# A change to a kernel

A Trainium2 kernel in raw Bass. Each change is traced through the code before it is run; then its result is given, and at the end why.

## The inputs

From the reference program:

~~~python
D_MODEL = 1024
BATCH = 1
SEQ = 512
DEPTH = 2
GRID_W = 64
CTX_LEN = 256
N_HEADS_TOTAL = 16
HEAD_DIM = D_MODEL // N_HEADS_TOTAL
N_HEADS_A = 4
N_KV_A = 2
N_HEADS_B = 4
DIFF_DIM = HEAD_DIM // 2
N_HEADS_C = 4
N_KV_C = 2
N_HEADS_D = 4
MIX_WIDTH = (N_HEADS_A + N_HEADS_B + N_HEADS_C + N_HEADS_D) * HEAD_DIM
Q_BLOCK = 128
WINDOW = 128
NA_ROWS = 8
NA_COLS = 16
ROPE_BASE = 10000.0
N_EXPERTS = 16
D_EXPERT = 1024
CAPACITY_FACTOR = 2
EPS = 1e-6
NEG_INF = -1e30
PROJ_WIDTHS = (
    N_HEADS_A * HEAD_DIM, N_KV_A * HEAD_DIM, N_KV_A * HEAD_DIM,
    N_HEADS_B * HEAD_DIM, N_HEADS_B * HEAD_DIM, N_HEADS_B * HEAD_DIM,
    N_HEADS_C * HEAD_DIM, N_KV_C * HEAD_DIM, N_KV_C * HEAD_DIM,
    N_HEADS_D * HEAD_DIM, N_HEADS_D * HEAD_DIM, N_HEADS_D * HEAD_DIM,
)
PROJ_DIM = sum(PROJ_WIDTHS)
SPLIT_POINTS = tuple(int(s) for s in np.cumsum(PROJ_WIDTHS)[:-1])
kernel_name = 'hybrid_dit_parallel_heads_ec_moe'
_drawn_inputs = setup_inputs
def setup_inputs(seed: int = 0) -> dict:
    key = jax.random.key(seed)
    ks = jax.random.split(key, 26)
    f32 = jnp.float32
    nrm = lambda k, shape, s: jax.random.normal(k, shape, f32) * s
    return {
        'x': nrm(ks[0], (BATCH, SEQ, D_MODEL), 1.0),
        'c': nrm(ks[1], (BATCH, D_MODEL), 1.0),
        'ctx': nrm(ks[2], (BATCH, CTX_LEN, D_MODEL), 1.0),
        'c_ctx': nrm(ks[3], (D_MODEL,), 1.0),
        'w_ada': nrm(ks[4], (DEPTH, D_MODEL, 6 * D_MODEL), 0.5 * D_MODEL ** -0.5),
        'b_ada': nrm(ks[5], (DEPTH, 6 * D_MODEL), 0.02),
        'g_pre_mix': 1.0 + nrm(ks[6], (DEPTH, D_MODEL), 0.05),
        'g_post_mix': 1.0 + nrm(ks[7], (DEPTH, D_MODEL), 0.05),
        'g_pre_ffn': 1.0 + nrm(ks[8], (DEPTH, D_MODEL), 0.05),
        'g_post_ffn': 1.0 + nrm(ks[9], (DEPTH, D_MODEL), 0.05),
        'w_in': nrm(ks[10], (DEPTH, D_MODEL, PROJ_DIM), D_MODEL ** -0.5),
        'w_out': nrm(ks[11], (DEPTH, MIX_WIDTH, D_MODEL), MIX_WIDTH ** -0.5),
        'q_gain_a': 1.0 + nrm(ks[12], (DEPTH, HEAD_DIM), 0.05),
        'k_gain_a': 1.0 + nrm(ks[13], (DEPTH, HEAD_DIM), 0.05),
        'lam_q1': nrm(ks[14], (DEPTH, DIFF_DIM), 0.1),
        'lam_k1': nrm(ks[15], (DEPTH, DIFF_DIM), 0.1),
        'lam_q2': nrm(ks[16], (DEPTH, DIFF_DIM), 0.1),
        'lam_k2': nrm(ks[17], (DEPTH, DIFF_DIM), 0.1),
        'subln_gain_b': 1.0 + nrm(ks[18], (DEPTH, HEAD_DIM), 0.05),
        'sink_c': nrm(ks[19], (DEPTH, N_HEADS_C), 0.5),
        'rpb_d': nrm(ks[20], (DEPTH, N_HEADS_D, 2 * NA_ROWS - 1, 2 * NA_COLS - 1), 0.5),
        'w_router': nrm(ks[21], (DEPTH, D_MODEL, N_EXPERTS), D_MODEL ** -0.5),
        'w_gate': nrm(ks[22], (DEPTH, N_EXPERTS, D_MODEL, D_EXPERT), D_MODEL ** -0.5),
        'w_up': nrm(ks[23], (DEPTH, N_EXPERTS, D_MODEL, D_EXPERT), D_MODEL ** -0.5),
        'w_down': nrm(ks[24], (DEPTH, N_EXPERTS, D_EXPERT, D_MODEL), D_EXPERT ** -0.5),
    }
def setup_inputs(seed=0):
    import zlib
    import numpy as np
    out = dict(_drawn_inputs(seed))
    spreads = {}
    factors = {'q_gain_a': 4.196, 'k_gain_a': 5.514, 'sink_c': 8.0}
    for name, (base, spread) in spreads.items():
        noise = np.random.default_rng([zlib.crc32(name.encode()), seed]).standard_normal(out[name].shape)
        drawn = base * np.exp(spread * noise) if base else spread * noise
        out[name] = jnp.asarray(drawn.astype(out[name].dtype))
    for name, factor in factors.items():
        out[name] = (out[name] * factor).astype(out[name].dtype)
    return out
~~~

## The kernel

This version passes the check below. Parts that the changes do not touch are left out, as marked.

~~~python
from contextlib import ExitStack
import math
import numpy as np
import concourse.bass as bass
from concourse import mybir
F32 = mybir.dt.float32
F32R = mybir.dt.float32r
U32 = mybir.dt.uint32
ALU = mybir.AluOpType
ACT = mybir.ActivationFunctionType
AX_X = mybir.AxisListType.X
P = 128
D = 1024
KC = D // P
SEQ, CTX = 512, 256
NT, NC = (SEQ + CTX) // P, CTX // P
DEPTH = 2
HD = 64
GRID_W = 64
PROJ = 2560
NE = 16
CAP_X, CAP_C = 2 * SEQ // NE, 2 * CTX // NE
EPS = 1e-6
NEG = -1e30
SCALE = HD ** -0.5
SCALE_B = (HD // 2) ** -0.5
INV_SCALE = 1.0 / SCALE
KiB = 256
GROUPS = [
    [("qa", 0, 256, 0), ("ka", 256, 128, 0), ("v", 384, 128, 0)],
    [("qb", 0, 256, 256), ("kb", 256, 256, 128)],
    [("v", 0, 256, 128), ("qc", 256, 256, 512)],
    [("kc", 0, 128, 384), ("v", 128, 128, 384), ("qd", 256, 256, 768)],
    [("kd", 0, 256, 512), ("v", 256, 256, 512)],
]
KV_SPAN = [(256, 512), (256, 512), (0, 256), (0, 256), (0, 512)]
def lam_init(l):
    return 0.8 - 0.6 * math.exp(-0.3 * l)
def rope_table():
    t = np.arange(SEQ)
    parts = []
    for dim in (HD, HD // 2):
        n = dim // 4
        inv = (np.float32(10000.0) ** (-np.arange(n, dtype=np.float32) / np.float32(n))).astype(np.float32)
        rows = (t // GRID_W).astype(np.float32)
        cols = (t % GRID_W).astype(np.float32)
        ang = np.concatenate([rows[:, None] * inv, cols[:, None] * inv], axis=-1).astype(np.float32)
        cos, sin = np.cos(ang), np.sin(ang)
        parts += [np.repeat(cos, 2, axis=1), np.stack([-sin, sin], axis=-1).reshape(SEQ, dim)]
    return np.concatenate(parts, axis=1).astype(np.float32)
def attention_plan():
    entries, scores, values, steps = [], [], [], []
    turned = 0
    def turn(l, t, x):
        nonlocal turned
        entries.append(dict(turn=True, l=l, t=t, mixer="ABCD"[x], x=x, no=turned, slot=len(entries),
                            before=len(scores)))
        turned += 1
        part.append(entries[-1])
    for l in range(DEPTH):
        part = []
        tiles = range(0 if l < DEPTH - 1 else NC, NT)
        order = [(t, x) for t in tiles for x in range(4)]
        turn(l, *order[0])
        for at, (t, x) in enumerate(order):
            i = t - NC
            mixer, no = "ABCD"[x], turned - 1
            for h in range(4):
                for c in range(2 if mixer == "B" else 1):
                    u = dict(turn=False, l=l, t=t, i=i, mixer=mixer, h=h, c=c, k=len(scores), slot=len(entries),
                             q=no)
                    if i < 0:
                        u["segs"], u["vt"] = [(0, 0, 256)], [0, 1]
                    elif mixer == "C":
                        first, n = max(i - 1, 0), 3 if 0 < i < NT - NC - 1 else 2
                        u["segs"] = [(0, 0, 256), (256, CTX + P * first, 256)]
                        if n == 3:
                            u["segs"].append((512, CTX + P * (first + 2), P))
                        u["vt"] = [0, 1] + [NC + first + j for j in range(n)]
                        u["left"] = i > 0
                        u["right"] = i < NT - NC - 1
                    else:
                        u["segs"], u["vt"] = [(0, 0, 512), (512, 512, 256)], list(range(NT))
                    u["nk"] = len(u["vt"]) * P
                    u["kv"] = (0, 2, 6, 8)[x] + (h // 2 if mixer in "AC" else h)
                    u["ocol"] = 256 * x + HD * h
                    scores.append(u)
                    entries.append(u)
                    part.append(u)
                    if mixer != "B" or c == 1:
                        u["m"] = len(values)
                        values.append(u)
                    if (h, c) == (1, 0) and at + 1 < len(order):
                        turn(l, *order[at + 1])
        steps.append(part)
    wide = diffs = 0
    for v in values:
        wide += v["nk"] > 512
        v["wide"] = wide
        diffs += v["mixer"] == "B"
        v["diffs"] = diffs
    out = []
    for l, part in enumerate(steps):
        rows = [dict(entry=u, turn=[], pv=[]) for u in part] + [dict(entry=None, turn=[], pv=[]) for _ in range(4)]
        base = part[0]["slot"]
        for v in values:
            if v["l"] == l:
                lag = 3 if v["mixer"] == "B" else 2
                rows[v["slot"] - base + lag]["turn"].append(v)
                rows[v["slot"] - base + lag + 1]["pv"].append(v)
        for no, row in enumerate(rows):
            row["no"] = no
        out.append(rows)
    return entries, scores, values, out
ENTRIES, SCORES, VALUES, STEPS = attention_plan()
TURNS = [e for e in ENTRIES if e["turn"]]
def _counts():
    raw_read, done = [], 0
    for l in range(DEPTH):
        for t in range(NT):
            for g in range(5):
                reads = not (g == 2 and l == DEPTH - 1 and t < NC)
                done += reads
                raw_read.append(done if reads else 0)
    p_last = []
    for u in SCORES:
        k = u["k"] - 4
        p_last.append(0 if k < 0 else min(v["m"] for v in VALUES if v["k"] >= k) + 1)
    sinks, done = [], 0
    for u in SCORES:
        done += u["mixer"] == "C"
        sinks.append(done)
    return raw_read, p_last, sinks
RAW_READ, P_LAST, SINKS = _counts()
ADA_ORDER = [q for i in range(8) for q in (8 + 2 * i, 9 + 2 * i, i)]
ROW_TILES = [(l, t) for l in range(DEPTH) for t in range(0 if l < DEPTH - 1 else NC, NT)]
LAYER_ROWS = [[n for n, (l, _) in enumerate(ROW_TILES) if l == k] for k in range(DEPTH)]
LAYER_SCORES = [[u["k"] for u in SCORES if u["l"] == k] for k in range(DEPTH)]
LAYER_VALUES = [[v["m"] for v in VALUES if v["l"] == k] for k in range(DEPTH)]
def hybrid_dit(nc, I, out, xn_dram, y_dram, rp_dram):
    with ExitStack() as ctx:
        def sb(name, shape, dt=F32):
            return ctx.enter_context(nc.sbuf_tensor(name, shape, dt))
        def sem(name):
            return ctx.enter_context(nc.semaphore(name))
        X = sb("X", [P, NT, D])
        ident = sb("ident", [P, P])
        ones = sb("ones", [P, P])
        bandL = sb("bandL", [P, P])
        bandR = sb("bandR", [P, P])
        colmask = sb("colmask", [P, GRID_W])
        rope = sb("rope", [P, NT - NC, 192])
        modcol = sb("modcol", [P, DEPTH, 48, 2])
        gcol = sb("gcol", [P, KC, 8])
        mscale = sb("mscale", [P, DEPTH, 2, 2, KC])
        gate = sb("gate", [P, DEPTH, 2, 2, KC])
        cT = sb("cT", [P, KC, 2])
        qkgain = sb("qkgain", [P, DEPTH, 2, HD])
        subgain = sb("subgain", [P, DEPTH, HD])
        sink8 = sb("sink8", [P, DEPTH, 4])
        nsink8 = sb("nsink8", [P, DEPTH, 4])
        lamv = sb("lamv", [P, DEPTH, 4, 32])
        lamp = sb("lamp", [P, DEPTH, 2, 32])
        lams = sb("lams", [P, DEPTH, 2])
        nlam = sb("nlam", [P, DEPTH])
        halfneg = sb("halfneg", [P, 8])
        st = sb("st", [P, 64])
        wr = sb("wr", [P, KC, NE])
        arena = sb("arena", [P, 170 * KiB])
        base = nc.lookup_mloc(arena).addr
        def at(kib, shape, parts=P, rounded=None):
            n = int(np.prod(shape))
            if rounded:
                v = nc.alloc_sbuf_tensor_at(rounded, [P, n], F32R, offset=base + int(kib * 1024))[0:parts, 0:n]
            else:
                v = arena[0:parts, int(kib * KiB):int(kib * KiB) + n]
            if len(shape) > 1:
                names = "abcd"[:len(shape)]
                v = v.rearrange(f"p ({' '.join(names)}) -> p {' '.join(names)}",
                                **{x: s for x, s in zip(names[1:], shape[1:])})
            return v
        ada_ring = [at(80 + 16 * s, [KC, 512]) for s in range(3)]
        ada_row = [at(128 + 2 * s, [512], parts=2) for s in range(4)]
        crow, crow2 = at(0, [D], parts=2), at(4, [D], parts=2)
        grow = at(8, [D], parts=8)
        win = [at(16 * g, [KC, 512]) for g in range(5)]
        Qrows = at(80, [NT, D])
        Krows = at(104, [NT, 768])
        V = at(122, [NT, 768])
        xn = at(140, [D])
        hT = [at(144 + 4 * s, [KC, P]) for s in range(2)]
        raw = [at(152 + 2 * s, [512]) for s in range(2)]
        tmp = [at(156, [384]), at(158, [256]), at(159, [256])]
        ada_piece = [at(160 + 4 * s, [4, 256]) for s in range(2)]
        ada_acc = [[at(100 + 2 * s + k, [256]) for k in range(2)] for s in range(2)]
        ada_bias = at(121, [P], parts=48)
        rpbT = at(0, [4, 14, GRID_W])
        Kst = at(14, [12, NT * P], rounded="Kst")
        Qst = [at(50 + 4 * s, [2, 4, P], rounded=f"Qst{s}") for s in range(2)]
        Qd_r = [at(58 + 4 * s, [2, 512], rounded=f"Qd{s}") for s in range(2)]
        Qd = [v.bitcast(F32) for v in Qd_r]
        Kd_r = [at(66 + 6 * s, [12, P], rounded=f"Kd{s}") for s in range(2)]
        Kd = [v.bitcast(F32) for v in Kd_r]
        wout = [at(x, [D]) for x in (104, 108, 112, 116, 66, 70, 74, 0)]
        Ost = Qrows
        Pb = [at(140 + 3 * s, [768]) for s in range(4)]
        PT = [at(152 + 3 * s, [768]) for s in range(2)]
        rp = at(169.5, [P], parts=60)
        OT = [at(140 + 4 * s, [KC, P]) for s in range(2)]
        junk = at(148, [D])
        upd = at(152, [D])
        diag = [at(152, [KC, P]), at(96, [KC, P])]
        GB = [at(160, [2, D]), at(104, [2, D])]
        RING = 6
        SLOT = (1, 2, 3, 0, 4, 5)
        unit = [at(16 * s, [4096]) for s in range(RING)]
        PIECES = 4
        w_hi, w_lo = ([at(96 + 8 * s + 4 * k, [2, 512], rounded=f"w_{'hl'[k]}{s}") for s in range(PIECES)] for k in range(2))
        xe = [at(128 + 4 * s, [D], parts=96) for s in range(2)]
        xeT = at(136, [KC, 96])
        xeT_hi, xeT_lo = ([at(139 + 6 * s + 3 * k, [KC, 96], rounded=f"xeT_{'hl'[k]}{s}") for s in range(2)] for k in range(2))
        hs = at(151, [D], parts=96)
        hsT = at(155, [KC, 96])
        sg = at(158, [2, 512], parts=96)
        ysc = [at(162 + 4 * s, [D], parts=96) for s in range(2)]
        affT = at(136, [NT * P], parts=NE)
        aff_rest = {0: at(139, [CTX], parts=NE), CTX: at(164, [SEQ], parts=NE)}
        fxn = [at(128 + 4 * s, [D]) for s in range(2)]
        fhT = [at(120 + 4 * s, [KC, P]) for s in range(2)]
        yrow = [at(128 + 4 * s, [D]) for s in range(2)]
        yupd = at(136, [D])
        zero = at(119, [512])
        vals = sb("vals", [NE, 96])
        idxu = sb("idxu", [NE, 96], U32)
        idxf = sb("idxf", [NE, 96])
        gT = sb("gT", [96, NE])
        idxT = sb("idxT", [96, NE + 1], U32)
        idc = sb("idc", [96, 4], U32)
        nmx = sb("nmx", [P, 8])
        sumx = sb("sumx", [P, 8])
        skx = sb("skx", [P, 8])
        rx = sb("rx", [P, 8])
        lg = sb("lg", [P, 2, NE])
        ps = ctx.enter_context(nc.psum_tensor("ps", [P, 8, 512], F32))
        def pb(b, n=1):
            return ps[:, b:b + n, :].rearrange("p b n -> p (b n)")
        s_in = sem("s_in")
        s_in2 = sem("s_in2")
        s_x = [sem("s_x0"), sem("s_x1")]
        s_const = sem("s_const")
        s_adaw = [sem(f"s_adaw{s}") for s in range(3)]
        s_csT = sem("s_csT")
        s_cs = sem("s_cs")
        s_adam = sem("s_adam")
        s_adab = [sem(f"s_adab{s}") for s in range(4)]
        s_adar = sem("s_adar")
        s_adat = sem("s_adat")
        s_mod = sem("s_mod")
        s_aw = [sem("s_aw0"), sem("s_aw1")]
        s_ap = sem("s_ap")
        s_ar = sem("s_ar")
        s_bl = sem("s_bl")
        s_zero = sem("s_zero")
        s_win = [sem(f"s_win{g}") for g in range(5)]
        s_ss = sem("s_ss")
        s_rs = sem("s_rs")
        s_xn = sem("s_xn")
        s_xt = sem("s_xt")
        s_ht = sem("s_ht")
        s_prj = sem("s_prj")
        s_raw = sem("s_raw")
        s_rawf = sem("s_rawf")
        s_hss = sem("s_hss")
        s_hrs = sem("s_hrs")
        s_kd = sem("s_kd")
        s_kt = sem("s_kt")
        s_kc = sem("s_kc")
        s_qh = sem("s_qh")
        s_ql = sem("s_ql")
        s_rpi = sem("s_rpi")
        s_rpz = sem("s_rpz")
        s_rpw = sem("s_rpw")
        s_rpl = sem("s_rpl")
        s_bias = sem("s_bias")
        s_wout = sem("s_wout")
        s_sc = sem("s_sc")
        s_mx = sem("s_mx")
        s_ex = sem("s_ex")
        s_sk = sem("s_sk")
        s_cb = sem("s_cb")
        s_tn = sem("s_tn")
        s_ta = sem("s_ta")
        s_tb = sem("s_tb")
        s_pv = sem("s_pv")
        s_o = sem("s_o")
        s_gd = sem("s_gd")
        s_gm = sem("s_gm")
        s_gb = sem("s_gb")
        s_bss = sem("s_bss")
        s_brs = sem("s_brs")
        s_on = sem("s_on")
        s_ot = sem("s_ot")
        s_oc = sem("s_oc")
        s_om = sem("s_om")
        s_oss = sem("s_oss")
        s_ors = sem("s_ors")
        s_xu = sem("s_xu")
        s_wr = sem("s_wr")
# ... lines 309 to 352 left out
        n_small = [0]
        def paired(q, mixer):
            d = HD // 2 if mixer == "B" else HD
            q = q.rearrange("p (h d) -> p h d", d=d)
            return (q.unsqueeze(2).broadcast_to([P, 256 // d, 2, d]),
                    lambda v: v.rearrange("p (h r d) -> p h r d", r=2, d=d))
        def kind(t):
            return 0 if t < NC else 1
        def first_tile(l):
            return 0 if l < DEPTH - 1 else NC
        N_CLEAR = sum(NT - first_tile(l) for l in range(DEPTH))
        @block.sync
        def _(sp):
            def small(dst, src):
                sp.dma_start(dst, src).then_inc(s_in, 16)
                n_small[0] += 1
# ... lines 369 to 372 left out
            def ada_load(n):
                if n >= 4:
                    sp.wait_ge(s_adat, n - 3)
                sp.dma_start(ada_row[n % 4], bass.AP(I["b_ada"].tensor, 512 * n, [[0, 2], [1, 512]])
                             ).then_inc(s_adab[n % 4], 16)
                if n >= 3:
                    sp.wait_ge(s_adam, n - 2)
                sp.dma_start(ada_ring[n % 3],
                             I["w_ada"][n // 12].rearrange("(c p) n -> p c n", p=P)[:, :, 512 * (n % 12):512 * (n % 12) + 512]
                             ).then_inc(s_adaw[n % 3], 16)
            def in2(dst, src):
                sp.dma_start(dst, src).then_inc(s_in2, 16)
# ... lines 385 to 417 left out
            for l in range(DEPTH):
# ... lines 419 to 440 left out
                def load_unit(e, part, slot):
                    if part < 4:
                        src = (wg, wu)[part % 2][e, :, :, 512 * (part // 2):512 * (part // 2) + 512]
                        dst = unit[slot].rearrange("p (c n) -> p c n", n=512)
                    else:
                        src = wd[e, :, 4 * (part - 4):4 * (part - 4) + 4, :]
                        dst = unit[slot].rearrange("p (c n) -> p c n", n=D)
                    sp.dma_start(dst, src).then_inc(s_w[slot], 16)
# ... lines 449 to 460 left out
                for e in range(NE):
                    E = NE * l + e
# ... lines 463 to 489 left out
        def _(pool):
            chain = [0]
            def link(ins):
                chain[0] += 1
                ins.then_inc(s_pch, 1)
                pool.wait_ge(s_pch, chain[0])
# ... lines 496 to 514 left out
            def inverse_root(dst, src, width, n_el, wait, done, value):
                pool.wait_ge(wait, value)
                link(pool.tensor_scalar(dst, src, 1.0 / width, EPS, ALU.mult, ALU.add))
                pool.tensor_tensor(dst, dst, halfneg[:, 0:n_el], ALU.pow).then_inc(done, 1)
            for l in range(DEPTH):
# ... lines 520 to 533 left out
                for e in TURNS:
                    if e["l"] != l:
                        continue
                    pool.wait_ge(s_qh, e["no"] + 1)
                    q, dup = paired(Qrows[:, e["t"], 256 * e["x"]:256 * e["x"] + 256], e["mixer"])
                    pool.tensor_tensor(dup(Qd_r[e["no"] % 2][:, 1]), q, dup(Qd[e["no"] % 2][:, 0]), ALU.subtract
                                       ).then_inc(s_ql, 1)
# ... lines 541 to 554 left out
                M = 96 if l < DEPTH - 1 else CAP_X
# ... lines 556 to 558 left out
                def gather(e):
                    E = NE * l + e
                    pool.tensor_copy(idc[0:M, e % 4:e % 4 + 1], idxT[0:M, e:e + 1]).then_inc(s_idc, 1)
                    pool.wait_ge(s_idc, E + 1)
                    if e >= 2:
                        pool.wait_ge(s_et, 2 * (E - 1))
                    pool.indirect_dma_start(out=xe[e % 2][0:M], out_offset=None, in_=xn_dram[l],
                                            in_offset=bass.IndirectOffsetOnAxis(idc[0:M, e % 4:e % 4 + 1], 0)
                                            ).then_inc(s_g[e % 2], 16)
                def split_xe(e):
                    E = NE * l + e
                    pool.wait_ge(s_ec, 2 * E + 2)
                    if e >= 2:
                        pool.wait_ge(s_pr, 16 * (E - 1))
                    full, hi, lo = xeT[:, :, 0:M], xeT_hi[e % 2][:, :, 0:M], xeT_lo[e % 2][:, :, 0:M]
                    link(pool.tensor_copy(hi, full))
                    pool.tensor_tensor(lo, full, hi.bitcast(F32), ALU.subtract).then_inc(s_xs, 1)
# ... lines 576 to 578 left out
                for e in range(NE):
                    E = NE * l + e
# ... lines 581 to 597 left out
        def _(pe):
# ... lines 599 to 607 left out
            def turn_piece(n):
                l, q = n // 12, n % 12
                pe.wait_ge(s_adar, n + 1)
                for j in range(4):
                    mm = pe.transpose(pb(4 + l)[:, 2 * (4 * q + j):2 * (4 * q + j) + 2],
                                      ada_row[n % 4][:, P * j:P * j + P], ident[0:2, 0:2])
                mm.then_inc(s_adat, 1)
            def turn_rows(n):
                pe.wait_ge(s_xn, n + 1)
                if n:
                    pe.wait_ge(s_ht, n)
                for c in range(KC):
                    mm = pe.transpose(pb(c // 4)[:, P * (c % 4):P * (c % 4) + P], xn[:, P * c:P * c + P], ident[:])
                mm.then_inc(s_xt, 1)
# ... lines 622 to 653 left out
            def gate_rows(s, banks):
                q = gate_no[0]
                pe.wait_ge(s_gd, q + 1)
                if q:
                    pe.wait_ge(s_gb, q)
                for h in range(2):
                    mm = pe.matmul(pb(banks[h]), ones[:], diag[s][:, 4 * h:4 * h + 4, :].rearrange("p c n -> p (c n)"),
                                   start=True, stop=True)
                mm.then_inc(s_gm, 1)
                gate_no[0] += 1
            for l in range(DEPTH):
                def only_kv(t):
                    return l == DEPTH - 1 and t < NC
                if l:
                    turn_rows(NT * l)
                for t in range(NT):
                    n = NT * l + t
                    pe.wait_ge(s_ht, n + 1)
                    for g in range(5):
                        G = 5 * n + g
# ... lines 674 to 697 left out
                for step in STEPS[l]:
                    u = step["entry"]
                    if u:
                        S = pb(2 * (u["slot"] % 2), 2)
# ... lines 702 to 709 left out
                    elif u:
                        r0, r1 = (HD * u["c"], HD * u["c"] + HD) if u["mixer"] == "B" else (0, P)
                        pe.wait_ge(s_ex, TURNS[u["q"]]["slot"] + 1)
                        for col, src, width in u["segs"]:
# ... lines 714 to 717 left out
                    for v in step["turn"]:
                        m, k = v["m"], v["k"]
                        if v["mixer"] == "B":
                            pe.wait_ge(s_cb, v["diffs"])
                        else:
                            pe.wait_ge(s_ex, v["slot"] + 1)
                        if m:
                            pe.wait_ge(s_ta, m)
                            pe.wait_ge(s_tb, v["wide"] - (v["nk"] > 512))
                        src = Pb[(k - 1) % 4] if v["mixer"] == "B" else Pb[k % 4]
                        for j in range(v["nk"] // P):
                            mm = pe.transpose(pb(4 + j // 4)[:, P * (j % 4):P * (j % 4) + P], src[:, P * j:P * j + P], ident[:])
# ... lines 730 to 742 left out
                def turn_out(n):
                    t = ROW_TILES[n][1]
                    pe.wait_ge(s_on, n + 1)
                    if n:
                        pe.wait_ge(s_oc, n)
                    for c in range(KC):
                        mm = pe.transpose(pb(c // 4)[:, P * (c % 4):P * (c % 4) + P], Ost[:, t, P * c:P * c + P], ident[:])
                    mm.then_inc(s_ot, 1)
                def turn_f(n):
                    pe.wait_ge(s_fxn, n + 1)
                    if n:
                        pe.wait_ge(s_lc, n)
                    for c in range(KC):
                        mm = pe.transpose(pb(6 + c // 4)[:, P * (c % 4):P * (c % 4) + P],
                                          fxn[n % 2][:, P * c:P * c + P], ident[:])
                    mm.then_inc(s_ft, 1)
                def logits(n):
                    pe.wait_ge(s_fh, n + 1)
                    pe.wait_ge(s_fv, n + 1)
                    for c in range(KC):
                        mm = pe.matmul(pb(6)[:, 0:NE], fhT[n % 2][:, c, :], wr[:, c, :],
                                       start=(c == 0), stop=(c == KC - 1))
                    mm.then_inc(s_lg, 1)
                def turn_aff(n):
                    pe.wait_ge(s_lp, n + 1)
                    pe.transpose(pb(7)[0:NE, 0:P], lg[:, n % 2, :], ident[:]).then_inc(s_lt, 1)
                def project(n, h):
                    if n >= 2:
                        pe.wait_ge(s_xu, n - 1)
                    pe.wait_ge(s_oc, n + 1)
                    for c in range(KC):
                        mm = pe.matmul(pb(2 + 2 * (n % 2) + h), OT[n % 2][:, c, :], wout[c][:, 512 * h:512 * h + 512],
                                       start=(c == 0), stop=(c == KC - 1))
                    if h == 1:
                        mm.then_inc(s_om, 1)
# ... lines 778 to 794 left out
                M = 96 if l < DEPTH - 1 else CAP_X
# ... lines 796 to 799 left out
                def turn_xe(e):
                    E = NE * l + e
                    pe.wait_ge(s_g[e % 2], 16 * (E // 2 + 1))
                    for half in range(2):
                        free = 2 * E if e == 0 else 2 * E - 3 + half
                        if free > 0:
                            pe.wait_ge(s_hsc, free)
                        for c in range(4 * half, 4 * half + 4):
                            mm = pe.transpose(pb(6 + half)[:, P * (c % 4):P * (c % 4) + M], xe[e % 2][0:M, P * c:P * c + P],
                                              ident[0:M, 0:M])
                        mm.then_inc(s_et, 1)
                def gate_up(e, half, part):
                    E = NE * l + e
# ... lines 813 to 826 left out
                def turn_hs(e, half):
                    E = NE * l + e
                    pe.wait_ge(s_hs, 2 * E + half + 1)
                    if e + 1 < NE:
                        pe.wait_ge(s_ec, 2 * (E + 1) + half + 1)
                    for c in range(4 * half, 4 * half + 4):
                        mm = pe.transpose(pb(6 + half)[:, P * (c % 4):P * (c % 4) + M], hs[0:M, P * c:P * c + P],
                                          ident[0:M, 0:M])
                    mm.then_inc(s_hst, 1)
                def down(e, half):
                    E = NE * l + e
                    pe.wait_ge(s_w[SLOT[4 + half]], 16 * (E + 1))
                    w = unit[SLOT[4 + half]].rearrange("p (c n) -> p c n", n=D)
                    pe.wait_ge(s_hsc, 2 * E + half + 1)
                    if half == 0 and E:
                        pe.wait_ge(s_yc, E)
                    for c in range(4):
                        for h in range(2):
                            mm = pe.matmul(pb(4 + h)[0:M, :], hsT[:, 4 * half + c, 0:M], w[:, c, 512 * h:512 * h + 512],
                                           start=(half == 0 and c == 0), stop=(half == 1 and c == 3))
                    mm.then_inc(s_wf, 1)
# ... lines 848 to 869 left out
        def _(act):
# ... lines 871 to 873 left out
            def gate_rows(s, banks):
                q = gate_no[0]
                act.wait_ge(s_gm, q + 1)
                for h in range(2):
                    ins = act.activation(GB[s][:, q % 2, 512 * h:512 * h + 512], pb(banks[h]), ACT.Copy)
                ins.then_inc(s_gb, 1)
                gate_no[0] += 1
            for l in range(DEPTH):
                rows = LAYER_ROWS[l]
                def square_rows(n):
                    t = n - NT * l
                    if n == NC:
                        act.wait_ge(s_x[1], 16)
                    if n:
                        act.wait_ge(s_rs, n)
                        act.wait_ge(s_xt, n)
                    act.activation(xn, X[:, t, :], ACT.Square, accum_out=st[:, 0:1]).then_inc(s_ss, 1)
                def modulate(n):
                    t = n - NT * l
                    act.wait_ge(s_xt, n + 1)
                    for c in range(KC):
                        ins = act.activation(hT[n % 2][:, c, :], pb(c // 4)[:, P * (c % 4):P * (c % 4) + P], ACT.Identity,
                                             scale=mscale[:, l, 0, kind(t), c:c + 1], bias=modcol[:, l, c, kind(t):kind(t) + 1])
                    ins.then_inc(s_ht, 1)
# ... lines 898 to 904 left out
                for t in range(NT):
                    n = NT * l + t
                    only_kv = l == DEPTH - 1 and t < NC
                    for g in range(5):
                        G = 5 * n + g
# ... lines 910 to 928 left out
                def high_parts(no):
                    e = TURNS[no]
                    q, dup = paired(Qrows[:, e["t"], 256 * e["x"]:256 * e["x"] + 256], e["mixer"])
                    if no >= 2:
                        act.wait_ge(s_sc, TURNS[no - 2]["slot"] + 1)
                    act.activation(dup(Qd_r[no % 2][:, 0]), q, ACT.Copy).then_inc(s_qh, 1)
# ... lines 935 to 945 left out
                for step in STEPS[l]:
# ... lines 947 to 953 left out
                    elif u:
# ... lines 955 to 959 left out
                        act.activation(Pb[k % 4][:, 0:u["nk"]], pb(2 * (u["slot"] % 2), 2)[:, 0:u["nk"]], ACT.Exp,
                                       bias=nmx[:, k % 8:k % 8 + 1], scale=SCALE_B if u["mixer"] == "B" else SCALE,
                                       accum_out=sumx[:, k % 8:k % 8 + 1]).then_inc(s_ex, 1)
                        if u["mixer"] == "C":
                            act.activation(skx[:, k % 8:k % 8 + 1], sink8[:, l, u["h"]:u["h"] + 1], ACT.Exp,
                                           bias=nmx[:, k % 8:k % 8 + 1], scale=SCALE).then_inc(s_sk, 1)
# ... lines 966 to 972 left out
                def store_out(n):
                    act.wait_ge(s_ot, n + 1)
                    if n >= 2:
                        act.wait_ge(s_om, n - 1)
                    act.activation(OT[n % 2].rearrange("p c n -> p (c n)"), pb(0, 2), ACT.Copy).then_inc(s_oc, 1)
                def square_out(n):
                    act.wait_ge(s_om, n + 1)
                    if n:
                        act.wait_ge(s_ors, n)
                        act.wait_ge(s_fss, n)
                    act.activation(junk, pb(2 + 2 * (n % 2), 2), ACT.Square, accum_out=st[:, 24:25]).then_inc(s_oss, 1)
                def store_f(n):
                    t = ROW_TILES[n][1]
                    act.wait_ge(s_ft, n + 1)
                    if n >= 2:
                        act.wait_ge(s_lg, n - 1)
                    for c in range(4):
                        ins = act.activation(fhT[n % 2][:, c, :], pb(6)[:, P * c:P * c + P], ACT.Identity,
                                             scale=mscale[:, l, 1, kind(t), c:c + 1],
                                             bias=modcol[:, l, 24 + c, kind(t):kind(t) + 1])
                    ins.then_inc(s_fh, 1)
                def square_f(n):
                    act.wait_ge(s_xu, n + 1)
                    if n:
                        act.wait_ge(s_frs, n)
                    act.activation(junk, X[:, ROW_TILES[n][1], :], ACT.Square, accum_out=st[:, 26:27]).then_inc(s_fss, 1)
                def exp_logits(n):
                    act.wait_ge(s_lm, n + 1)
                    if n >= 2:
                        act.wait_ge(s_lt, n - 1)
                    act.activation(lg[:, n % 2, :], pb(6)[:, 0:NE], ACT.Exp, bias=st[:, 32 + n % 2:33 + n % 2],
                                   accum_out=st[:, 34 + n % 2:35 + n % 2]).then_inc(s_le, 1)
# ... lines 1005 to 1017 left out
                M = 96 if l < DEPTH - 1 else CAP_X
                def modulate_xe(e):
                    E = NE * l + e
# ... lines 1021 to 1032 left out
                def exp_gate(e, half):
                    E = NE * l + e
                    act.wait_ge(s_pr, 16 * E + 8 * half + 8)
                    if E:
                        act.wait_ge(s_hs, 2 * (E - 1) + half + 1)
                    act.activation(sg[0:M, half, :], pb(2 * half)[0:M, :], ACT.Exp, scale=-1.0).then_inc(s_eg, 1)
                def high_pieces(e, first, last):
                    if e == NE:
                        return
                    for q in range(first, last):
                        part, piece = q // 4, 16 * (NE * l + e) + q
                        if q % 4 == 0:
                            act.wait_ge(s_w[SLOT[part]], 16 * (NE * l + e + 1))
                        if piece >= PIECES:
                            act.wait_ge(s_pr, piece - PIECES + 1)
                        act.activation(w_hi[piece % PIECES].rearrange("p c n -> p (c n)"),
                                       unit[SLOT[part]][:, D * (q % 4):D * (q % 4) + D], ACT.Copy).then_inc(s_hi, 1)
# ... lines 1050 to 1052 left out
                def store_y(e):
                    E = NE * l + e
                    act.wait_ge(s_wf, 2 * E + 2)
                    if e >= 2:
                        act.wait_ge(s_sct, 16 * (E - 1))
                    for h in range(2):
                        ins = act.activation(ysc[e % 2][0:M, 512 * h:512 * h + 512], pb(4 + h)[0:M, :], ACT.Copy,
                                             scale=gT[0:M, e:e + 1])
                    ins.then_inc(s_yc, 1)
# ... lines 1062 to 1082 left out
        def _(dve):
            chain = [0]
            def link(ins):
                chain[0] += 1
                ins.then_inc(s_vch, 1)
                dve.wait_ge(s_vch, chain[0])
# ... lines 1089 to 1096 left out
            def normalise(n):
                dve.wait_ge(s_rs, n + 1)
                if n:
                    dve.wait_ge(s_xt, n)
                dve.tensor_scalar(xn, X[:, n % NT, :], st[:, 1:2], None, ALU.mult).then_inc(s_xn, 1)
            def modulation(l):
                for s in range(2):
                    for k in range(2):
                        dve.scalar_tensor_tensor(mscale[:, l, s, k, :], modcol[:, l, 24 * s + 8:24 * s + 16, k], 1.0,
                                                 gcol[:, :, 4 * s + l], ALU.add, ALU.mult)
                        ins = dve.tensor_tensor(gate[:, l, s, k, :], modcol[:, l, 24 * s + 16:24 * s + 24, k],
                                                gcol[:, :, 4 * s + 2 + l], ALU.mult)
                ins.then_inc(s_mod, 1)
# ... lines 1110 to 1149 left out
            def gate_rows(l, s, k):
                q = gate_no[0]
                if q:
                    dve.wait_ge(s_gm, q)
                for c in range(KC):
                    ins = dve.tensor_scalar(diag[s][:, c, :], ident[:], gate[:, l, s, k, c:c + 1], None, ALU.mult)
                ins.then_inc(s_gd, 1)
                gate_no[0] += 1
            for l in range(DEPTH):
# ... lines 1159 to 1173 left out
                def place(what, width, dst, t, src):
                    dim = HD // 2 if what[1] == "b" else HD
                    out = (Qrows if what[0] == "q" else Krows)[:, t, dst:dst + width]
                    if what[1] == "d" or t < NC:
                        return dve.tensor_copy(out, src)
                    rotate(src, t, width // dim, dim)
                    return dve.tensor_tensor(out, tmp[1][:, 0:width], tmp[2][:, 0:width], ALU.add)
                if l:
                    normalise(NT * l)
                for t in range(NT):
                    n = NT * l + t
                    only_kv = l == DEPTH - 1 and t < NC
                    for g in range(5):
                        G = 5 * n + g
# ... lines 1188 to 1255 left out
                for step in STEPS[l]:
                    u = step["entry"]
                    if u and not u["turn"]:
                        k, S = u["k"], pb(2 * (u["slot"] % 2), 2)
                        dve.wait_ge(s_sc, u["slot"] + 1)
                        if u["mixer"] == "C" and u["i"] >= 0:
                            if u["left"]:
                                link(dve.tensor_tensor(S[:, 256:384], S[:, 256:384], bandL[:], ALU.add))
                            if u["right"]:
                                e = u["nk"]
                                link(dve.tensor_tensor(S[:, e - P:e], S[:, e - P:e], bandR[:], ALU.add))
                        if u["mixer"] == "D" and u["i"] >= 0:
                            s0 = 6 - 2 * u["i"]
                            link(dve.tensor_tensor(S[:, 256:768], S[:, 256:768],
                                                   rpbT[:, u["h"], s0:s0 + 8, :].rearrange("p s c -> p (s c)"), ALU.add))
                        nm = nmx[:, k % 8:k % 8 + 1]
                        link(dve.tensor_reduce(nm, S[:, 0:u["nk"]], AX_X, ALU.max, negate=True))
                        if u["mixer"] == "C":
                            dve.tensor_scalar(nm, nm, nsink8[:, l, u["h"]:u["h"] + 1], SCALE, ALU.min, ALU.mult).then_inc(s_mx, 1)
                        else:
                            dve.tensor_scalar(nm, nm, SCALE_B if u["mixer"] == "B" else SCALE, None, ALU.mult).then_inc(s_mx, 1)
                    j = step["no"]
                    prev = STEPS[l][j - 1]["entry"] if j else None
                    if prev and not prev["turn"] and prev["mixer"] == "B" and prev["c"] == 1:
                        k = prev["k"]
                        dve.wait_ge(s_ex, prev["slot"] + 1)
# ... lines 1282 to 1295 left out
                    for v in step["pv"]:
                        m, k = v["m"], v["k"]
                        dst = Ost[:, v["t"], v["ocol"]:v["ocol"] + HD]
                        if v["mixer"] == "B":
                            dve.wait_ge(s_pv, m + 1)
                            dve.tensor_copy(dst, pb(6 + m % 2)[:, 0:HD]).then_inc(s_o, 1)
                        else:
                            r = rx[:, k % 8:k % 8 + 1]
                            if v["mixer"] == "C":
                                dve.wait_ge(s_sk, SINKS[k])
                                link(dve.tensor_tensor(sumx[:, k % 8:k % 8 + 1], sumx[:, k % 8:k % 8 + 1],
# ... lines 1307 to 1325 left out
                def update(n):
                    t = ROW_TILES[n][1]
                    dve.wait_ge(s_ors, n + 1)
                    link(dve.scalar_tensor_tensor(upd, pb(2 + 2 * (n % 2), 2), st[:, 25:26], GB[0][:, kind(t), :],
                                                  ALU.mult, ALU.mult))
                    dve.tensor_tensor(X[:, t, :], X[:, t, :], upd, ALU.add).then_inc(s_xu, 1)
                def normalise_f(n):
                    dve.wait_ge(s_frs, n + 1)
                    if n >= 2:
                        dve.wait_ge(s_ft, n - 1)
                        dve.wait_ge(s_fst[n % 2], 16 * (n // 2))
                    dve.tensor_scalar(fxn[n % 2], X[:, ROW_TILES[n][1], :], st[:, 27:28], None, ALU.mult).then_inc(s_fxn, 1)
                def store_f(n):
                    t = ROW_TILES[n][1]
                    dve.wait_ge(s_ft, n + 1)
                    if n >= 2:
                        dve.wait_ge(s_lg, n - 1)
                    for c in range(4, 8):
                        ins = dve.tensor_scalar(fhT[n % 2][:, c, :], pb(7)[:, P * (c - 4):P * (c - 4) + P],
                                                mscale[:, l, 1, kind(t), c:c + 1], modcol[:, l, 24 + c, kind(t):kind(t) + 1],
                                                ALU.mult, ALU.add)
                    ins.then_inc(s_fv, 1)
                def affinities(n):
                    dve.wait_ge(s_lg, n + 1)
                    dve.tensor_reduce(st[:, 32 + n % 2:33 + n % 2], pb(6)[:, 0:NE], AX_X, ALU.max, negate=True
                                      ).then_inc(s_lm, 1)
                    dve.wait_ge(s_le, n + 1)
                    link(dve.reciprocal(st[:, 36 + n % 2:37 + n % 2], st[:, 34 + n % 2:35 + n % 2]))
                    dve.tensor_scalar(lg[:, n % 2, :], lg[:, n % 2, :], st[:, 36 + n % 2:37 + n % 2], None, ALU.mult
                                      ).then_inc(s_lp, 1)
                def store_aff(n):
                    t = ROW_TILES[n][1]
                    dve.wait_ge(s_lt, n + 1)
                    dve.tensor_copy(affT[:, P * t:P * t + P], pb(7)[0:NE, 0:P]).then_inc(s_lc, 1)
                def top(lo, hi, cap, col):
                    src = affT[:, lo:hi]
                    for r in range(col, col + cap, 8):
                        link(dve.max(vals[:, r:r + 8], src))
                        ins = dve.max_index(idxu[:, r:r + 8], vals[:, r:r + 8], src)
                        if r + 8 < col + cap:
                            rest = aff_rest[lo]
                            ins = dve.match_replace(rest, vals[:, r:r + 8], src, -1.0)
                            src = rest
                        link(ins)
                    return dve.tensor_scalar(idxf[:, col:col + cap], idxu[:, col:col + cap],
                                             float(lo - P * first_tile(l)), None, ALU.add)
# ... lines 1372 to 1392 left out
                M = 96 if l < DEPTH - 1 else CAP_X
# ... lines 1394 to 1396 left out
                def low_pieces(e, first, last):
                    if e == NE:
                        return
                    for q in range(first, last):
                        part, piece = q // 4, 16 * (NE * l + e) + q
                        dve.wait_ge(s_hi, piece + 1)
                        hi, lo = (v[piece % PIECES].rearrange("p c n -> p (c n)") for v in (w_hi, w_lo))
                        dve.tensor_tensor(lo, unit[SLOT[part]][:, D * (q % 4):D * (q % 4) + D], hi.bitcast(F32),
                                          ALU.subtract).then_inc(s_lo, 1)
                def hidden(e, half):
                    E = NE * l + e
                    dve.wait_ge(s_eg, 2 * E + half + 1)
                    g = sg[0:M, half, :]
                    link(dve.tensor_scalar(g, g, 1.0, None, ALU.add))
                    link(dve.reciprocal(g, g))
                    link(dve.tensor_tensor(g, g, pb(2 * half)[0:M, :], ALU.mult))
                    if E:
                        dve.wait_ge(s_hst, 2 * (E - 1) + half + 1)
                    dve.tensor_tensor(hs[0:M, 512 * half:512 * half + 512], g, pb(2 * half + 1)[0:M, :], ALU.mult
                                      ).then_inc(s_hs, 1)
                def store_hidden(e, half):
                    E = NE * l + e
                    dve.wait_ge(s_hst, 2 * E + half + 1)
                    if E:
                        dve.wait_ge(s_wf, 2 * E)
                    dve.tensor_copy(hsT[:, 4 * half:4 * half + 4, 0:M],
                                    pb(6 + half).rearrange("p (c n) -> p c n", n=P)[:, :, 0:M]).then_inc(s_hsc, 1)
# ... lines 1424 to 1447 left out
_INS = ["x", "c", "ctx", "c_ctx", "w_ada", "b_ada", "g_pre_mix", "g_post_mix", "g_pre_ffn", "g_post_ffn", "w_in", "w_out",
        "q_gain_a", "k_gain_a", "lam_q1", "lam_k1", "lam_q2", "lam_k2", "subln_gain_b", "sink_c", "rpb_d", "w_router",
        "w_gate", "w_up", "w_down"]
def kernel(**inputs):
# ... lines 1452 to 1456 left out
    aps = {n[3:]: nc.dram_tensor(n, a.shape, F32, kind="ExternalInput").ap() for n, a in arrays.items()}
    out = nc.dram_tensor("out_0", (1, SEQ, D), F32, kind="ExternalOutput").ap()
    def scratch(name, shape):
        return nc.dram_tensor(name, shape, F32, kind="Internal").ap()
# ... lines 1461 to 1467 left out
~~~

## The check

Each version is built for the chip and then run in the instruction-level simulator with its race detector on. The run must end, and the outputs must be finite and agree with the reference within bounds. A version can fail by a data race, a semaphore race, a deadlock, NaN or inf, wrong values, a read of memory that it has not written, or a refusal by the build. The simulator fills memory that was never written with NaN and refuses most reads of bytes that still belong to an earlier tile. The race detector takes semaphore waits and drains, with what follows from them, as order. Queue order serves between TensorE's matmuls and transposes, except in the row-tile case below; on another engine it does not order a compute instruction's write after an earlier compute instruction's read, whatever the distance. It also counts as data races, when nothing orders them, two engines on one PSUM bank and 32-partition quadrant, reads included; two matmuls from different row tiles of one tiling mode into one bank and quadrant; and two Pool instructions in which different Q7 cores both read or both write the same 16 partitions, the cores being counted from each operand's start partition. A wait on an engine's compute instruction covers its earlier compute instructions. Most reads of SBUF or PSUM bytes last written under another tensor's name are refused, padding included.

## Change 1, to the kernel above

~~~diff
--- before.py
+++ after.py
@@ -105,7 +105,7 @@
         base = part[0]["slot"]
         for v in values:
             if v["l"] == l:
-                lag = 3 if v["mixer"] == "B" else 2
+                lag = 4 if v["mixer"] == "B" else 2
                 rows[v["slot"] - base + lag]["turn"].append(v)
                 rows[v["slot"] - base + lag + 1]["pv"].append(v)
         for no, row in enumerate(rows):
~~~

### Trace

1. One hunk, in `attention_plan`: `lag` for mixer B goes from 3 to 4. It moves B values one row later in `rows[...]["turn"]` and `rows[...]["pv"]`. It touches the row order of transposes into banks 4 and 5, the lifetime of `Pb[(k - 1) % 4]`, and waits on `s_ta`, `s_tb`, `s_cb`, `s_tn`, `s_pv`. No shape or address changes.

2. Row indices. `rows` has `len(part) + 4` entries, and a B value needs row `slot - base + 5`. Could that overrun? The last entries of a layer are D entries, so the last B slot has eight C and D scores plus turn entries behind it. The index is in range.

3. Slots for layer 0, tile 0. Turn entry 0; A: h0 slot 1, h1 slot 2, turn entry 3, h2 slot 4, h3 slot 5. B: h0c0 6, h0c1 7, h1c0 8, turn entry 9, h1c1 10, h2c0 11, h2c1 12, h3c0 13, h3c1 14. C: h0 15, h1 16, turn entry 17, h2 18, h3 19. Values: A is m = 0..3, B is m = 4..7 (slots 7, 10, 12, 14), C begins at m = 8 (slot 15).

4. Score buffers inside B. The combined rows for m = 4 (k = 5) are in `Pb[(k - 1) % 4]` = Pb[0], which the exponential of k = 8 overwrites. Does the later transpose lose them? `P_LAST[8]` takes the smallest m with `v["k"] >= 4`, namely m = 4, and gives 5. That count follows the value, not its row, and the transposes up to m = 4 are still issued in value order, so the bound still names the right transpose. The line that applies it in the ACT block is left out. The count itself is unaffected by the lag.

5. Does that bound close a cycle inside B? k = 8 sits at slot 11, and m = 4 is now transposed at row 7 + 4 = 11, after the slot 11 score on the PE queue. That transpose waits `s_cb` at 1, which DVE produces at row 8, when `prev` is slot 7. Nothing there needs the exponential of slot 11. For m = 6 (slot 12), the transpose is at row 16, while k = 12 at slot 15 needs `P_LAST` = 7. The slot 16 score uses the bank pair that slot 14 used, so its exponential, not slot 15's, is what frees the pair. No cycle shows.

6. New transpose rows: m = 4 at 11, m = 5 at 14, m = 6 at 16, m = 7 at 18. C keeps lag 2: m = 8 at row 15 + 2 = 17, m = 9 at row 18. Under lag 3, m = 7 and m = 8 both fell in row 17, appended in value order. Now m = 8 is in row 17 and m = 7 in row 18, so the order is inverted.

7. Does the code rely on value order? The PE loop has `if m: pe.wait_ge(s_ta, m)` before the transposes. For m = 8 this asks for `s_ta >= 8`. This wait guards reuse of bank 4, one `s_ta` increment per value copied out. By row 17 the PE queue holds transposes for m = 0..6 only, seven values, so `s_ta` can stand at 7.

8. What could give the eighth increment? The copy of m = 7 needs the transpose of m = 7, which stands in row 18 of the same PE program, behind the blocked wait. The copy of m = 8 needs the transpose that the wait itself blocks. The copying lines are left out, but neither value has data in PSUM before PE passes the wait. The PE stream takes its waits in program order, so it stays at row 17.

9. Does this spread? ACT's exponential at slot 18 is k = 14, with `P_LAST[14]` = 8, the transpose of m = 7, also behind that wait. DVE at row 18 waits for `s_sc` at 19, which PE cannot produce. The same inversion would occur at each B to C boundary, at the first already in layer 0, tile 0, on every schedule.

10. Other rows: A before B keeps order, since m = 3 is at row 7 and m = 4 at row 11; B to B spacing of 2 or 3 slots keeps order.

11. Weighing: the buffer reuse in steps 4 and 5 gives no printed fault. The inverted order in steps 6 to 8 blocks PE at `s_ta >= 8` with only seven increments possible. That stop is certain, so a hang is the forecast.

Verdict before the run: it deadlocks (chance of passing: 3 in 100).

### Result

The version deadlocked.

~~~text
DeadlockException: Deadlock detected!
simulate(): machine quiescent with 22 timeline(s) still parked — deadlock:
  core 0 I-12935: parked on SemWait { wait: SyncWait { sync_type: semaphore, id: 155, ant_name: Some("s_tn"), wait_mode: sem_ge_imm, wait_value: Some(9), wait_reg: None }, receive_overhead_ns: 4 }
  core 0 I-17542: parked on SemWait { wait: SyncWait { sync_type: semaphore, id: 158, ant_name: Some("s_pv"), wait_mode: sem_ge_imm, wait_value: Some(7), wait_reg: None }, receive_overhead_ns: 7 }
  core 0 I-2591: parked on SemWait { wait: SyncWait { sync_type: semaphore, id: 156, ant_name: Some("s_ta"), wait_mode: sem_ge_imm, wait_value: Some(8), wait_reg: None }, receive_overhead_ns: 12 }
  core 0 I-282: parked on SemWait { wait: SyncWait { sync_type: semaphore, id: 158, ant_name: Some("s_pv"), wait_mode: sem_ge_imm, wait_value: Some(96), wait_reg: None }, receive_overhead_ns: 0 }
  core 0 I-857: parked on SemWait { wait: SyncWait { sync_type: semaphore, id: 142, ant_name: Some("s_qh"), wait_mode: sem_ge_imm, wait_value: Some(7), wait_reg: None }, receive_overhead_ns: 35 }
[cut]
~~~

## Trying a fix

Steps 6 to 8 found it: the wait on `s_ta` for 8 is m = 8's ahead of m = 7; `s_tn` for 9 is likely its copy, `s_pv` for 7 DVE's output of m = 6. Transposes must keep value order; C needs lag 3.

~~~diff
--- before.py
+++ after.py
@@ -106,5 +106,5 @@
         for v in values:
             if v["l"] == l:
-                lag = 4 if v["mixer"] == "B" else 2
+                lag = {"A": 2, "B": 4, "C": 3, "D": 2}[v["mixer"]]
                 rows[v["slot"] - base + lag]["turn"].append(v)
                 rows[v["slot"] - base + lag + 1]["pv"].append(v)
~~~

In tile 0, m = 7 and m = 8 share row 18 in value order and m = 9 takes row 19, the old shape one row later. At C to D, m = 11 and m = 12 share row 22, then m = 13. `P_LAST[16]` to `P_LAST[19]` name transposes in rows 18 to 22, before their slots 20 to 24. The risk is a left-out wait tied to row distance, but the B rows already ran as far as row 17. Chance of passing: 92 in 100.

The patched version passed the check.

The pass confirms that mixer C at lag 3 restores value order and that the left-out waits tolerate the new rows; the patched version was not run on a chip. It cures the fault and keeps B at lag 4. It gives up C's earlier rows. "C needs lag 3" is too strong: m = 8 needs row 18 or later, which other row placements also give. The readings of `s_tn` and of the reuse waits rest partly on left-out lines.

## Why change 1 failed

The deciding rule is the code's: `if m: pe.wait_ge(s_ta, m)` counts copies in value order, while the rows set the order in which PE issues the transposes. Before the change, B at lag 3 and C at lag 2 could at worst share a row, where values are appended in order. A chip would hang too; the Trainium skill's page on debugging hangs names unsatisfiable semaphore waits as a cause.

The trace in hindsight. The forecast was right, and steps 6 to 8 decided it.

Step 9 is false in "DVE at row 18 waits for `s_sc` at 19": the wait on `s_pv` at 7, `m + 1` for m = 6, belongs to row 12 + 4 + 1 = 17, so DVE stops there first. Step 2 says "plus turn entries"; one turn entry follows the last B slot of a layer.

Steps 7 and 8 took one `s_ta` increment per value from left-out lines; the parked value fits it. The first run did not test the buffer reuse of steps 4 and 5 beyond this stop. The patched version, with B still at lag 4, ran through it and passed.

To carry over. When a schedule offset changes for one kind of item only, list the resulting issue rows across the boundary between kinds. Check that they still follow the order in which a counting wait such as `pe.wait_ge(s_ta, m)` numbers the items.
